# A change to a kernel

A Trainium2 kernel in Tile. Each change is traced through the code before it is run; then its result is given, and at the end why.

## The inputs

From the reference program:

~~~python
D_MODEL = 1024
BATCH = 1
SEQ = 1024
DEPTH = 1
CTX_LEN = 256
GRID_W = 64
N_MOD = 6
EPS = 1e-6
GLA_HEADS = 4
GLA_DK = 64
GLA_DV = 128
GLA_LR = 16
GLA_TAU = 16.0
GLA_CHUNK = 64
ML_HEADS = 4
ML_DH = 128
ML_CHUNK = 64
CONV_K = 3
N_GROUPS = 4
EXP_PER_GROUP = 8
N_EXPERTS = N_GROUPS * EXP_PER_GROUP
TOP_K = 2
D_EXPERT = 512
MOE_BLOCK = 128
GLA_QK_W = GLA_HEADS * GLA_DK
GLA_V_W = GLA_HEADS * GLA_DV
ML_W = ML_HEADS * ML_DH
MIX_W = GLA_V_W + ML_W
IN_SPLITS = (GLA_QK_W, GLA_QK_W, GLA_V_W, GLA_V_W, 2 * GLA_LR, 2 * ML_W, ML_W, ML_W, 2 * ML_HEADS, 2 * ML_HEADS)
IN_W = sum(IN_SPLITS)
MIX_WIDTH = 512
N_BRANCH = 4
MLA_HEADS = 8
QK_NOPE = 64
QK_ROPE = 32
V_HEAD = 64
Q_LORA = 384
KV_LORA = 256
ROPE_THETA = 10000.0
Q_BLOCK = 128
POOL_WINDOWS = (2, 4, 8, 16)
POOL_GROUP = MIX_WIDTH // 4
SSD_HEADS = 8
SSD_HEADDIM = 64
SSD_GROUPS = 2
SSD_STATE = 64
SSD_CHUNK = 128
CONV_WIDTH = 4
SSD_XBC = SSD_HEADS * SSD_HEADDIM + 2 * SSD_GROUPS * SSD_STATE
LRU_BLOCKS = 8
def setup_inputs(seed=0):
    out = dict(first_inputs(seed))
    for name, value in second_inputs(seed + 1).items():
        if name != "x":
            out[name + "_2"] = value
    return out
def setup_inputs(seed=0):
    import zlib
    import numpy as np
    out = dict(_drawn_inputs(seed))
    spreads = {}
    factors = {'ml_conv_b': 8.0,
     'ml_i_b': 8.0,
     'ml_norm_g': 3.014,
     'router_group_b': 3.49,
     'router_expert_b': 4.253,
     'q_norm_2': 8.0,
     'kv_norm_2': 8.0,
     'ssd_conv_b_2': 48.168,
     'ssd_d_2': 39.336,
     'lru_conv_b_2': 12.986,
     'lru_b_a_2': 200.0,
     'lru_b_i_2': 64.0,
     'g_ple_2': 200.0,
     'pool_scale_2': 5.961,
     'ssd_dt_bias_2': 64.0,
     'ssd_a_log_2': 8.0,
     'ssd_norm_2': 8.0,
     'lru_w_a_2': 2.925,
     'g_mlp_2': 3.628}
    for name, (base, spread) in spreads.items():
        noise = np.random.default_rng([zlib.crc32(name.encode()), seed]).standard_normal(out[name].shape)
        drawn = base * np.exp(spread * noise) if base else spread * noise
        out[name] = __import__('jax').numpy.asarray(drawn.astype(out[name].dtype))
    for name, factor in factors.items():
        out[name] = (out[name] * factor).astype(out[name].dtype)
    return out
~~~

## The kernel

This version passes the check below. Parts that the changes do not touch are left out, as marked.

~~~python
from contextlib import ExitStack
import numpy as np
import concourse.bass as bass
import concourse.tile as tile
from concourse import mybir
F32 = mybir.dt.float32
F32R = mybir.dt.float32r
BF16 = mybir.dt.bfloat16
I32 = mybir.dt.int32
AF = mybir.ActivationFunctionType
OP = mybir.AluOpType
AX = mybir.AxisListType
PSUM = bass.MemoryType.PSUM
EPS = 1e-6
NEG = -1e30
BLOCKS = ((128,) * 3 + (64,), (128,) * 2 + (64,), (128, 64)) + ((128,),) * 5 + ((64,),) * 10 + ((32,),) * 11 + ((64,), (32,), (32,))
# ... lines 17 to 23 stand in the diff
    v = np.asarray(v).reshape(-1)
    return v.reshape(-1, 128).T
def _ttile(w):
    k, m = w.shape
# ... lines 28 to 34 left out
def _layout(inp):
# ... lines 36 to 42 left out
    gq, gk, gv, gg, glr, mqk, mv, mo, mi, mf = np.split(
# ... lines 44 to 57 left out
    def put(name, a):
        CV[name] = (sum(c.shape[1] for c in cv), a.shape[1])
        cv.append(a)
# ... lines 61 to 84 left out
    cap = np.float32([sum(b) for b in BLOCKS] + [0] * 96)
    base = np.float32([128 * sum(len(b) for b in BLOCKS[:i]) for i in range(32)] + [0] * 96)
    number = p + 1e5 * np.maximum(p - (31 - FIXED), 0)
# ... lines 88 to 90 left out
    o["rtc"] = np.concatenate([np.stack([cap, base, 128 * NB - cap, p, number, 5000 + 2 * p], 1), token.reshape(128, 32),
                               np.tile(number[:32], (128, 1))], 1).astype(np.float32)
# ... lines 93 to 98 left out
    o["ew"] = np.concatenate([g["expert_w_in"][0], g["expert_w_out"][0]], 1).reshape(32, 12, 128, 1024)
# ... lines 100 to 102 left out
    c_q, c_kv, k_r, u_pool, z, xbc, dt, lru_g, lru_x, gates = np.split(G["w_in"], pts, axis=1)
# ... lines 104 to 110 left out
    for h in range(8):
        n, r = uq[:, h, :64], uq[:, h, 64:]
        rs = np.concatenate([r[:, 16:], r[:, :16]], 1)
        uqt.append(_ttile(np.concatenate([n, r, rs] if h % 2 == 0 else [r, rs, n], 1)))
# ... lines 115 to 120 left out
    for j, n in enumerate(("lru_w_a", "lru_w_i")):
# ... lines 122 to 135 left out
class Kern:
    def __init__(self, es, tc, I, O, taps):
# ... lines 138 to 140 left out
        self.dr = es.enter_context(tc.tile_pool(name="dram", bufs=1, space=bass.MemoryType.DRAM))
        self.n = 0
        self.consts()
    def pool(self, es, name, bufs, **k):
        return es.enter_context(self.tc.tile_pool(name=name, bufs=bufs, reuse_waits="tile", **k))
    def tap(self, name, src, view=None):
# ... lines 147 to 150 left out
        pool = es.enter_context(self.tc.tile_pool(name="ps", bufs=1, space=PSUM, reuse_waits="tile"))
# ... lines 152 to 154 left out
    def psum(self, tag="p", shape=(128, 512)):
        pool, n = self.bk[tag]
        return pool.tile(list(shape), F32, tag="b" + tag, name="p" + tag, bufs=n)
    def consts(self):
# ... lines 159 to 163 left out
        self.ident = cp.tile([128, 128], F32, name="ident")
        nc.vector.tensor_scalar(self.ident, it, 0.0, None, op0=OP.is_equal)
# ... lines 166 to 170 left out
        self.cle = cp.tile([128, 128], F32, name="cle")
        nc.vector.tensor_scalar(self.cle, it, 0.0, NEG, op0=OP.is_lt, op1=OP.mult)
# ... lines 173 to 185 left out
    def split(self, hi, lo, src, eng=None):
        self.nc.scalar.activation(hi, src, AF.Copy)
        (eng or self.nc.vector).tensor_tensor(lo, src, hi.bitcast(F32), op=OP.subtract)
# ... lines 189 to 197 left out
    def load_t(self, pl, src, kn=8, raw_bufs=2, bufs=2, tag="t"):
        raw = pl.tile([128, kn, 128], F32, tag=tag + "raw", name="traw", bufs=raw_bufs)
        self.nc.sync.dma_start(raw, src)
        hi = pl.tile([128, kn, 128], F32R, tag=tag + "hi", name="thi", bufs=bufs)
        lo = pl.tile([128, kn, 128], F32R, tag=tag + "lo", name="tlo", bufs=bufs)
        self.split(hi, lo, raw)
        return raw, hi, lo
    def proj_t(self, W, H, ntok, evac, kn=8, tag="d"):
        _, hi, lo = W
# ... lines 207 to 212 left out
    def load_n(self, pl, src, n=4, raw_bufs=3, bufs=6, rp=None, engs=()):
        out = []
        for i in range(n):
            raw = (rp or pl).tile([128, 2, 512], F32, tag="nraw", name="nraw", bufs=raw_bufs)
            self.nc.sync.dma_start(raw, src[i])
            hi = pl.tile([128, 2, 512], F32R, tag="nhi", name="nhi", bufs=bufs)
            lo = pl.tile([128, 2, 512], F32R, tag="nlo", name="nlo", bufs=bufs)
# ... lines 220 to 222 left out
    def tok_n(self, p, W, H, t, kn=8):
        s = slice(t * 128, t * 128 + 128)
        for k in range(kn):
            _, hi, lo = W[k // 2]
            self.mm3(p, (H[0][:, k, s], H[1][:, k, s]), (hi[:, k % 2], lo[:, k % 2]), k == 0, k == kn - 1)
    def bcast_load(self, dst, src, off, n):
        self.nc.sync.dma_start(dst, bass.AP(tensor=src.tensor, offset=src.offset + off, ap=[[0, dst.shape[0]], [1, n]]))
    def phase_a(self, keep):
# ... lines 231 to 245 left out
        with ExitStack() as es:
# ... lines 247 to 252 left out
            wp = self.pool(et, "wAT", 2)
            with ExitStack() as e2:
# ... lines 255 to 372 left out
                cs = tp.tile([128, 8, 256], F32, tag="ada", name="cs", bufs=5)
# ... lines 374 to 386 left out
            self.sm = kp.tile([72, 1280], F32, name="sm")
            sp = self.pool(et, "sAT", 2)
# ... lines 389 to 397 left out
            for j in range(8):
# ... lines 399 to 403 left out
                raw = sp.tile([128, 16, 64], F32, tag="craw", name="craw")
# ... lines 405 to 458 left out
            sp = self.pool(es, "sAN", 2)
            wp = self.pool(es, "wAN", 2)
# ... lines 461 to 463 left out
            for j in range(4):
                W = self.load_n(wp, I["wAN"][j], raw_bufs=1, bufs=5)
                if j < 2:
                    pcx = [self.psum() for _ in range(2)]
                    for k in range(8):
                        for t in range(2):
                            c = slice(t * 128, t * 128 + 128)
                            _, hi, lo = W[k // 2]
# ... lines 472 to 513 left out
        ps = self.psum()
# ... lines 515 to 539 left out
    def step(self, d, j):
# ... lines 541 to 581 left out
    def gla_prep(self, gp, p, d, qkf):
# ... lines 583 to 591 left out
        T = gp.tile([128, 8, 128], F32, tag=f"T{d}", name="T")
# ... lines 593 to 675 left out
        ps = self.psum()
# ... lines 677 to 701 left out
        ps = self.psum()
# ... lines 703 to 716 left out
        ps = self.psum()
# ... lines 718 to 766 left out
    def mlstm_out(self, pl, c, ip):
# ... lines 768 to 777 left out
        at = pl.tile([128, 4, 128], F32, tag="at", name="at", bufs=2)
# ... lines 779 to 781 left out
        for d in range(2):
            pu = self.psum("s")
# ... lines 784 to 787 left out
            D = pl.tile([128, 4, 128], F32, tag="D", name="D", bufs=2)
# ... lines 789 to 820 left out
        W = []
# ... lines 822 to 902 left out
    def first(self):
        nc, I = self.nc, self.I
        with ExitStack() as e1:
# ... lines 906 to 912 left out
                self.SM = self.pool(e1, "sm", 1).tile([128, 8, 8, 129], F32, name="SM", bufs=1)
# ... lines 914 to 937 left out
            with ExitStack() as e3:
# ... lines 939 to 941 left out
                wp = [self.pool(e3, f"wO{j}", 1, side="right") for j in range(3)]
# ... lines 943 to 960 left out
    def top2(self, pl, t):
# ... lines 962 to 964 left out
        def first(mx, at, vals):
# ... lines 966 to 972 left out
        V.scalar_tensor_tensor(g(e), o[:, :4, None].to_broadcast([128, 4, 8]), 1e30, g(self.L[:, t, 4:]), op0=OP.mult, op1=OP.add)
        first(m1, i1, e)
        V.tensor_scalar(o, fm, i1, None, op0=OP.is_equal)
        V.scalar_tensor_tensor(e, o, -3e30, e, op0=OP.mult, op1=OP.add)
        first(m2, i2, e)
        V.scalar_tensor_tensor(self.eM[:, t], fm, i2, o, op0=OP.is_equal, op1=OP.add)
        V.tensor_tensor(self.eC[:, t + 1], self.eC[:, t], self.eM[:, t], op=OP.add)
    def route(self, rp):
# ... lines 981 to 991 left out
        pc, pk, pr, pt = [self.psum() for _ in range(4)]
        nc.tensor.matmul(pc[:, :32], self.ones, C[:, 8], start=True, stop=True)
        nc.tensor.matmul(pc[:32, 32:33], C[:, 8], self.ones[:, :1], start=True, stop=True)
        be = lambda x: x[:, None, :].to_broadcast([128, 8, 32])
        oh = [T(128, 8, 32, tag=f"oh{j}") for j in range(2)]
        for j in range(2):
            V.tensor_tensor(oh[j], be(self.fm), self.top[:, 2 * j + 3, :, None].to_broadcast([128, 8, 32]), op=OP.is_equal)
# ... lines 999 to 1001 left out
        less, more, at, rc = T(32, 32), T(32, 32), T(32, 32), T(32, 1)
# ... lines 1003 to 1005 left out
        V.tensor_scalar(at, fo[:32, :32], rc, None, op0=OP.is_equal)
        nc.tensor.matmul(pk[:32, :32], self.ones[:32, :32], less, start=True, stop=True)
        nc.tensor.matmul(pk[:1, 32:64], part[:32], at, start=True, stop=True)
        rank = T(32, 32)
        V.tensor_scalar(rank, pk[:32, :32], part[:32], None, op0=OP.is_equal)
        self.ord = self.mk.tile([1, 32], I32, name="ord")
        V.tensor_copy(self.ord, pk[:1, 32:64])
        V.tensor_scalar(cnt, pc[:, :32], 127.0, None, op0=OP.add)
        for i, c in enumerate((capc, basec, novc)):
            tm = nc.tensor.matmul(pk[:, 64 + i * 32:96 + i * 32], c[:32].to_broadcast([32, 128]), rank, start=True, stop=True)
        pcap, pbase, pnov = [pk[:, 64 + i * 32:96 + i * 32] for i in range(3)]
        fl = lambda x: x.rearrange("p t e -> p (t e)")
        with self.tc.issue_after(tm.ins):
# ... lines 1019 to 1043 left out
        for j in range(2):
            E = P if j else V
            a, e, b = T(128, 8, 128, dt=BF16), T(128, 8, NT, dt=BF16, tag=f"oh{j}"), T(128, 8, 2, NT, dt=BF16)
            V.tensor_tensor(a, fo[:, None, :].to_broadcast([128, 8, 128]), row[:, :, j, None].to_broadcast([128, 8, 128]),
                            op=OP.is_equal)
            V.tensor_tensor(e, fo[:, None, :NT].to_broadcast([128, 8, NT]), blk[:, :, j, None].to_broadcast([128, 8, NT]),
                            op=OP.is_equal)
            E.tensor_tensor(b, e[:, :, None, :].to_broadcast([128, 8, 2, NT]),
                            tok[:, :, j, :, None].to_broadcast([128, 8, 2, NT]), op=OP.mult)
# ... lines 1053 to 1056 left out
        free = T(128, NT)
        V.tensor_scalar(free, pt[:, :NT], 0.0, big, op0=OP.is_equal, op1=OP.mult)
        V.scalar_tensor_tensor(free, pt[:, NT:2 * NT], 256.0, free, op0=OP.mult, op1=OP.add)
        V.scalar_tensor_tensor(self.tabf, pt[:, :NT], -1.0, free, op0=OP.add, op1=OP.add)
# ... lines 1061 to 1063 left out
        last = V.tensor_scalar(self.gidx, self.sidx, 1, None, op0=OP.arith_shift_right)
        with self.tc.issue_after(last.ins):
# ... lines 1066 to 1075 left out
            gm, _, m1, _, m2, _ = [self.top[:, i] for i in range(6)]
            ex, gs, e2, den = T(128, 8, 4), T(128, 8), T(128, 8), T(128, 8)
            V.tensor_tensor(ex, self.L[:, :, 0:4], gm[:, :, None].to_broadcast([128, 8, 4]), op=OP.subtract)
# ... lines 1079 to 1085 left out
            V.tensor_tensor(self.wt[:, :, 0], gs, den, op=OP.mult)
            V.tensor_tensor(self.wt[:, :, 1], self.wt[:, :, 0], e2, op=OP.mult)
        self.iof = fo[:, :NT]
    def gather(self, n, xg, g_idx, s_idx):
# ... lines 1090 to 1117 stand in the diff
            for i in range(4):
                k = q * 4 + i
# ... lines 1120 to 1143 stand in the diff
        self.scatter(128, y, s_idx)
    def block_packed(self, pl, W, xg, s_idx):
        nc = self.nc
        one = lambda shape, name, dt=F32R: pl.tile(shape, dt, tag=name, name=name, bufs=1)
        lo, hi = slice(0, 64), slice(64, 128)
        def packed(name, kn, src):
            pt = self.psum("y128")
            for i in range(kn):
                nc.tensor.transpose(pt[:, i * 64:i * 64 + 64], src[lo, i * 128:i * 128 + 128], self.ident[lo, lo])
            v = pt[:, :kn * 64].rearrange("p (i t) -> p i t", i=kn)
            x = one([128, kn, 128], name)
            self.split(x[:, :, lo], x[:, :, hi], v)
# ... lines 1156 to 1170 stand in the diff
        ga = one([128, 512], "ga", F32)[lo]
        for j in range(2):
# ... lines 1173 to 1180 stand in the diff
        for j in range(2):
            c = slice(j * 512, j * 512 + 512)
            whole(y[lo, c], p[j], y[lo, c])
        self.scatter(64, y, s_idx)
    def block_plain(self, pl, W, n, xg, s_idx, ps):
        nc = self.nc
# ... lines 1187 to 1192 stand in the diff
                k = q * 4 + i
                nc.tensor.transpose(pt[:, i * 128:i * 128 + n], xg[lo, k * 128:k * 128 + 128], self.ident[lo, lo])
            src = pt.rearrange("p (i t) -> p i t", i=4)[:, :, :n]
            if q:
# ... lines 1197 to 1224 stand in the diff
        self.scatter(n, y, s_idx)
    def block_small(self, pl, W, xg, s_idx, ps):
        nc = self.nc
        one = lambda shape, name: pl.tile(shape, F32, tag=name, name=name, bufs=1)
# ... lines 1229 to 1246 stand in the diff
            return o
        pg = self.psum("g" + ps)
        yield from products(pg, x, 0, 8)
        o, ga = halves(pg, "od"), one([128, 512], "ga")
# ... lines 1251 to 1262 stand in the diff
        for i in range(2):
            nc.vector.tensor_tensor(y[:, i * 512:i * 512 + 512], o[q[i]], py[q[i]], op=OP.add)
        self.scatter(n, y, s_idx)
# ... lines 1266 to 1278 stand in the diff
        return lambda c: self.I["ew"][bass.ds(v, 1), c].rearrange("o p f -> p (o f)")
# ... lines 1280 to 1287 stand in the diff
            xg = pl.tile([128, 1024], F32, name=f"xg{len(todo)}", bufs=1) if len(todo) < xgs else todo[len(todo) - xgs][1]
            if len(todo) < xgs:
                nc.gpsimd.memset(xg, 0.0)
            todo.append((n, xg, self.gidx[:n, b:b + 1], self.sidx[:n, b:b + 1]))
        for a in todo[:xgs]:
# ... lines 1293 to 1359 stand in the diff
                nc.gpsimd.memset(xg, 0.0)
                cnt = pl.tile([128, 1], F32, name="cnt")
                nc.vector.memset(cnt, float(NB))
                end = nc.values_load(self.nblk[0:1, 0:1], min_val=0, max_val=NT - NB)
                with tc.For_i(0, end, 1):
# ... lines 1365 to 1375 left out
                    si = pl.tile([128, 1], I32, tag="si", name="si", bufs=1)
                    nc.vector.tensor_copy(si, sv)
                    gi = pl.tile([128, 1], I32, tag="gi", name="gi", bufs=1)
                    nc.vector.tensor_scalar(gi, si, 1, None, op0=OP.arith_shift_right)
# ... lines 1380 to 1386 stand in the diff
        self.tap("wt", self.wt)
    def ple_up(self, pl):
        nc, I = self.nc, self.I
        self.pwd = self.dr.tile([1024, 1024], F32, name="pwd")
        def load(src):
            r = pl.tile([128, 2, 256], F32, tag="pr", name="pr", bufs=1)
            nc.sync.dma_start(r, src)
            return r
        for h in range(2):
            ph, pq = [pl.tile([128, 2, 512], F32R, tag=n, name=n, bufs=1) for n in ("ph", "pq")]
            for i in range(2):
                s = slice(i * 256, i * 256 + 256)
                t = h * 512 + i * 256
                self.split(ph[:, :, s], pq[:, :, s], load(I["pT"][:, :, t:t + 256].rearrange("k p t -> p k t")))
            for c in range(4):
                wh, wl = [pl.tile([128, 2, 256], F32R, tag=n, name=n, bufs=1) for n in ("wh", "wl")]
                s = slice(c % 2 * 256, c % 2 * 256 + 256)
                self.split(wh, wl, load(I["wple"][c // 2, 0, :, :, s]))
                for t in range(4):
# ... lines 1406 to 1413 left out
                    yield
    def to_T(self, src, t, H, gain, tag="p"):
        nc = self.nc
        s = slice(t * 128, t * 128 + 128)
        for q in range(2):
            pt = self.psum(tag)
            for i in range(4):
                k = q * 4 + i
                nc.tensor.transpose(pt[:, i * 128:i * 128 + 128], src[:, k * 128:k * 128 + 128], self.ident)
# ... lines 1423 to 1428 left out
    def rms(self, pl, src, scr, tag="rms"):
        nc = self.nc
        s1 = pl.tile([128, 1], F32, tag=tag, name="rms", bufs=3)
        nc.scalar.activation(scr, src, AF.Square, accum_out=s1)
        self.rsq(s1, s1, 1024)
        return s1
    def combine(self, p0, pl, H, tab):
        nc, I = self.nc, self.I
        self.x2d = self.dr.tile([1024, 1024], F32, name="x2d")
        self.zd = self.dr.tile([1024, 512], F32, name="zd")
        g2 = p0.tile([128, 1024], F32, name="g2", bufs=1)
        fg = p0.tile([128, 1024], F32, name="fg", bufs=1)
        first = []
        for t in range(8):
# ... lines 1443 to 1446 left out
            if t == 0:
                nc.sync.dma_start(x, self.x1d[rows])
                self.bcast_load(g2, self.md, 3 * 1024, 1024)
                self.bcast_load(fg, I["final_norm_g"], 0, 1024)
# ... lines 1451 to 1453 left out
            if t == 0:
                self.later = [ld.ins]
# ... lines 1456 to 1462 left out
            with ExitStack() as eo:
                for f in first:
                    eo.enter_context(self.tc.issue_after(f))
                E = nc.gpsimd if t > 1 else nc.vector
                for i, c in enumerate(parts):
# ... lines 1468 to 1480 left out
                pw = nc.gpsimd.tensor_tensor(r, r, self.nhalf[:, :2], op=OP.pow)
                b = pl.tile([128, 1024], F32, tag="cb", name="cb", bufs=2)
                ts = nc.vector.tensor_scalar(b, a, r[:, 1:2], None, op0=OP.mult)
            if t == 0:
                first = [ts.ins, pw.ins]
            self.to_T(b, t, H, "g_mix")
            if t == 2:
                self.later += [ts.ins, act.ins]
# ... lines 1489 to 1522 left out
    def mla_prep(self, H, tab):
# ... lines 1524 to 1526 left out
        with ExitStack() as es:
# ... lines 1528 to 1546 left out
            def latent(pl, j0, n, gain, name, d):
                hi = pl.tile([128, n, 1024], F32R, name=name + "h")
                lo = pl.tile([128, n, 1024], F32R, name=name + "l")
# ... lines 1550 to 1604 left out
        pl = self.pool(es, "att", 1)
# ... lines 1606 to 1671 left out
    def conv4(self, pl, raw, acc, w, i, bias):
        nc = self.nc
        nc.scalar.activation(acc, raw, AF.Identity, bias=bias, scale=self.col(w, i * 4 + 3))
        for k in (2, 1, 0):
            s = 3 - k
            nc.vector.scalar_tensor_tensor(acc[:, s:], raw[:, :1024 - s], self.col(w, i * 4 + k), acc[:, s:],
                                           op0=OP.mult, op1=OP.add)
    def pooling(self, H):
        nc, I = self.nc, self.I
        with ExitStack() as es:
            pl = self.pool(es, "pool", 1)
            wp = pl.tile([128, 4, 128], F32, name="wp")
            nc.sync.dma_start(wp, I["wpool"])
# ... lines 1685 to 1689 left out
            for g in range(4):
# ... lines 1691 to 1695 left out
                src = u
                for s in range(g + 1):
                    d = 1 << s
                    o = pl.tile([128, 1024], F32, tag=f"w{s % 2}", name="ws", bufs=2)
                    nc.vector.tensor_tensor(o[:, d:], src[:, d:], src[:, :1024 - d], op=OP.add)
                    nc.vector.tensor_copy(o[:, :d], src[:, :d])
                    src = o
                d_ = pl.tile([128, 1024], F32, tag="d", name="d", bufs=2)
                nc.vector.scalar_tensor_tensor(d_[:, w:], src[:, w:], 1.0 / w, u[:, w:], op0=OP.mult, op1=OP.subtract)
                nc.vector.tensor_tensor(d_[:, :w], src[:, :w], tf[:, :w], op=OP.mult)
                nc.vector.tensor_tensor(d_[:, :w], d_[:, :w], u[:, :w], op=OP.subtract)
                y = pl.tile([128, 1024], F32, tag="y", name="y", bufs=2)
                for h in range(2):
                    p = self.psum()
                    nc.tensor.matmul(p, wp[:, g], d_[:, h * 512:h * 512 + 512], start=True, stop=True)
                    nc.scalar.activation(y[:, h * 512:h * 512 + 512], p, AF.Copy, scale=self.col("pool_scale", g))
                nc.sync.dma_start(self.yd[1][:, g], y)
    def softplus(self, pl, out, z, tag, neg=False):
# ... lines 1714 to 1730 left out
    def lru(self, H):
        nc, I = self.nc, self.I
        with ExitStack() as es:
# ... lines 1734 to 1739 left out
            for j in range(4):
                raw = pl.tile([128, 1024], F32, tag="lraw", name="lraw", bufs=2)
                def ev(h, p):
                    nc.scalar.activation(raw[:, h * 512:h * 512 + 512], p, AF.Copy)
                self.proj_t(self.tile2(12 + j), H, 1024, ev)
                xc = pl.tile([128, 1024], F32, tag="lxc", name="lxc", bufs=2)
                self.conv4(pl, raw, xc, "lcw", j, self.col("lru_conv_b", j))
# ... lines 1747 to 1773 left out
    def ssd(self, H):
        nc, I = self.nc, self.I
        with ExitStack() as es:
# ... lines 1777 to 1780 left out
            for j in range(6):
                raw = pl.tile([128, 1024], F32, tag="sraw", name="sraw", bufs=2)
                def ev(h, p):
                    nc.scalar.activation(raw[:, h * 512:h * 512 + 512], p, AF.Copy)
                self.proj_t(self.tile2(6 + j), H, 1024, ev)
                self.conv4(pl, raw, xT[:, j], "scw", j, self.col("ssd_conv_b", j))
# ... lines 1787 to 1790 left out
            nc.vector.tensor_scalar(dt, dt, rv[:64, 2:3], None, op0=OP.add)
            R = pl.tile([64, 2, 128], F32, name="R")
            self.softplus(pl, R[:, 0], dt, "ssp")
            ah = pl.tile([64, 1], F32, name="ah")
# ... lines 1795 to 1800 stand in the diff
            nc.tensor.transpose(ps[:1, 128:192], R[:, 1, 127:128], self.ident[:64, :64])
            dtc = pl.tile([128, 64], F32, name="dtc")
            nac = pl.tile([128, 64], F32, name="nac")
            eac = pl.tile([128, 64], F32, name="eac")
            ar = pl.tile([1, 64], F32, name="ar")
            nc.vector.tensor_copy(dtc, ps[:, 0:64])
            nc.vector.tensor_scalar(nac, ps[:, 64:128], -1.0, None, op0=OP.mult)
# ... lines 1808 to 1812 left out
            nc.vector.tensor_tensor(dec, nac, pb[:, :64], op=OP.add)
# ... lines 1814 to 1820 left out
            self.bcast_load(db, I["ssd_d"], 0, 8)
# ... lines 1822 to 1825 left out
            for c in range(8):
# ... lines 1827 to 1830 left out
                for i in range(4):
                    nc.tensor.transpose(px[:, i * 128:i * 128 + 128], xT[:, i, s], self.ident)
                nc.tensor.transpose(pB[:, :128], xT[:, 4, s], self.ident)
# ... lines 1834 to 1836 left out
                nc.scalar.activation(bn, pB[:, :128], AF.Copy)
                col = lambda t: t[:, c:64:8, None].to_broadcast([128, 8, 64])
                xd = pl.tile([128, 512], F32, tag="xd", name="xd", bufs=2)
                xe = pl.tile([128, 512], F32, tag="xe", name="xe", bufs=2)
# ... lines 1841 to 1856 stand in the diff
                for g in range(2):
                    r = slice(g * 64, g * 64 + 64)
                    pc = self.psum()
                    nc.tensor.matmul(pc[:, :128], xT[r, 4, s], xT[r, 5, s], start=True, stop=True)
                    nc.vector.tensor_tensor(D[:, g * 4:g * 4 + 4], D[:, g * 4:g * 4 + 4],
                                            pc[:, None, :128].to_broadcast([128, 4, 128]), op=OP.mult)
                    if c:
                        p = self.psum()
                        nc.tensor.matmul(p[:, :256], xT[r, 5, s], S[r], start=True, stop=True)
                        yo.append(p)
                for h in range(8):
                    nc.tensor.matmul(py[:, h * 64:h * 64 + 64], D[:, h], xd[:, h * 64:h * 64 + 64], start=True, stop=True)
                y = pl.tile([128, 512], F32, tag="sy", name="sy", bufs=2)
                nc.vector.tensor_tensor(h8(y), h8(xn), db[:, :, None].to_broadcast([128, 8, 64]), op=OP.mult)
                nc.vector.tensor_tensor(y, y, py, op=OP.add)
                if c:
                    t = pl.tile([128, 512], F32, tag="st", name="st", bufs=1)
                    for g in range(2):
                        nc.vector.tensor_tensor(h8(t)[:, g * 4:g * 4 + 4], yo[g][:, :256].rearrange("p (h d) -> p h d", h=4),
                                                eac[:, g * 32 + c:g * 32 + c + 25:8, None].to_broadcast([128, 4, 64]), op=OP.mult)
                    nc.vector.tensor_tensor(y, y, t, op=OP.add)
                if c < 7:
# ... lines 1879 to 1885 left out
                    else:
                        nc.vector.tensor_tensor(Sn.rearrange("p (h d) -> p h d", h=4), S.rearrange("p (h d) -> p h d", h=4),
                                                dS[:, :, c:c + 1].to_broadcast([128, 4, 64]), op=OP.mult)
# ... lines 1889 to 1897 left out
                for i in range(4):
                    nc.tensor.transpose(pt[:, i * 128:i * 128 + 128], y[:, i * 128:i * 128 + 128], self.ident)
                nc.vector.tensor_tensor(yt, pt.rearrange("p (i t) -> p i t", i=4),
                                        self.col("ssd_norm", 0, 4)[:, :, None].to_broadcast([128, 4, 128]), op=OP.mult)
                nc.sync.dma_start(self.yd[2][:, :, s], yt)
    def gates(self, H, fill):
        nc = self.nc
        for n, b in enumerate((1, 3, 2, 0)):
            for j in range(8):
# ... lines 1907 to 1911 left out
                if n * 8 + j > 20:
                    for _ in range(2):
                        next(fill, None)
    def merge(self, M):
        nc, I = self.nc, self.I
        with ExitStack() as es:
            pls = [self.pool(es, f"merge{i}", 1) for i in range(2)]
            for n, b in enumerate((1, 3, 2, 0)):
# ... lines 1920 to 1922 left out
                for i in range(4):
                    yr = pls[0].tile([128, 1024], F32, tag="yr", name="yr", bufs=2)
                    nc.sync.dma_start(yr, self.yd[b][:, i])
                    self.split(yh[:, i], yl[:, i], yr)
                for j in range(8):
                    sg = []
                    for h in range(2):
                        sg.append(pls[0].tile([128, 512], F32, tag="sg", name="sg", bufs=3))
# ... lines 1931 to 1943 left out
        pl = self.pool(es, "out2", 1)
# ... lines 1945 to 1961 left out
    def ff(self, es, pools, H, X):
        nc, I = self.nc, self.I
        pl = self.pool(es, "ff", 1)
        pools.append(pl)
        for g in range(16):
# ... lines 1967 to 1969 left out
            for i in range(2):
                raw = pl.tile([128, 1024], F32, tag="fraw", name="fraw", bufs=2)
                nc.sync.dma_start(raw, I["ff2"][g, :, i])
                hi = pl.tile([128, 1024], F32R, tag="fhi", name="fhi", bufs=3)
                lo = pl.tile([128, 1024], F32R, tag="flo", name="flo", bufs=3)
# ... lines 1975 to 1996 left out
        W = [self.load_n(p, I["wpg"][j], raw_bufs=1, bufs=4, rp=p1) for j, p in enumerate((p1, p2))]
# ... lines 1998 to 2031 left out
    def second(self):
# ... lines 2033 to 2036 left out
        with ExitStack() as e1:
# ... lines 2038 to 2064 left out
            with ExitStack() as e2:
                wp = self.pool(e2, "wO2", 1, side="right")
# ... lines 2067 to 2109 left out
~~~

## The check

Each version is built for the chip and then run in the instruction-level simulator with its race detector on. The run must end, and the outputs must be finite and agree with the reference within bounds. A version can fail by a data race, a semaphore race, a deadlock, NaN or inf, wrong values, a read of memory that it has not written, or a refusal by the build. The simulator fills memory that was never written with NaN and refuses most reads of bytes that still belong to an earlier tile. Tile gives a tile its slot at its first write; tiles of one tag take their slots in the order in which the code first writes them, while other ready work may be reordered; a deadlock over slots is found when the kernel is built.

## Change 1, to the kernel above

~~~diff
--- before.py
+++ after.py
@@ -17,7 +17,10 @@
 FIXED = 3
 NB = sum(len(b) for b in BLOCKS)
 NT = 64
-MANY = (30, 29, 3, 4, 0, 5, 1, 6, 2, 7)
+MANY = (30, 29, 0, 1, 2, 3, 4, 5, 6, 7)
+FEW = (31,) + tuple(range(8, 29))
+PLACES = {"ew": 10, "ehi": 12, "elo": 16}
+TWELFTH, LANDING = 1.45, 1.5
 FIRST = (8, 10, 0, 12, 14, 4, -1, 1, 5, -2, 2, 6, 3, 7)
 DVQ = (2, 6)
 def _cols(v):
@@ -1090,28 +1093,17 @@
         self.nc.gpsimd.indirect_dma_start(out=xg[:n], out_offset=None, in_=self.h2d,
                                           in_offset=bass.IndirectOffsetOnAxis(ap=g_idx, axis=0),
                                           bounds_check=1023, oob_is_err=False)
-    def weights(self, pl, src):
-        have = {}
-        def W(c):
-            if c not in have:
-                raw = pl.tile([128, 1024], F32, tag="eraw", name="eraw", bufs=4)
-                self.nc.scalar.dma_start(raw, src(c))
-                hi = pl.tile([128, 1024], F32R, tag="ehi", name="ehi", bufs=12)
-                lo = pl.tile([128, 1024], F32R, tag="elo", name="elo", bufs=12)
-                self.split(hi, lo, raw)
-                have[c] = hi, lo
-            return have[c]
-        return W
     def early_weights(self, pl, src):
         W = []
         for c in range(12):
             tag = ("ehi", "elo")[c % 2]
-            W.append(pl.tile([128, 1024], F32, tag=tag, name=tag, bufs=12))
+            W.append(pl.tile([128, 1024], F32, tag=tag, name=tag, bufs=PLACES[tag]))
             self.nc.sync.dma_start(W[c], src(c))
-        return W.__getitem__
+        return W
     def block(self, pl, W, xg, s_idx):
         nc = self.nc
         one = lambda shape, name, dt=F32R: pl.tile(shape, dt, tag=name, name=name, bufs=1)
+        yield 0.9, 2.2, ()
         xh, xl = one([128, 8, 128], "xh"), one([128, 8, 128], "xl")
         for q in range(2):
             pt = self.psum("y128")
@@ -1120,24 +1112,23 @@
                 nc.tensor.transpose(pt[:, i * 128:i * 128 + 128], xg[:, k * 128:k * 128 + 128], self.ident)
             s = slice(q * 4, q * 4 + 4)
             self.split(xh[:, s], xl[:, s], pt.rearrange("p (i t) -> p i t", i=4))
-        yield
         pg, pu = self.psum("g128"), self.psum("g128")
         for k in range(8):
+            yield 1.37, 2.2 * (k == 7), (k,)
             self.pair((pg, pu), (xh[:, k], xl[:, k]), W(k), k == 0, k == 7)
-            yield
         ga = one([128, 512], "ga", F32)
         nc.scalar.activation(ga, pg, AF.Silu)
         nc.vector.tensor_tensor(ga, ga, pu, op=OP.mult)
+        yield 0.44, 1.6, ()
         pt = self.psum("y128")
         for i in range(4):
             nc.tensor.transpose(pt[:, i * 128:i * 128 + 128], ga[:, i * 128:i * 128 + 128], self.ident)
         ah, al = one([128, 4, 128], "ah"), one([128, 4, 128], "al")
         self.split(ah, al, pt.rearrange("p (i t) -> p i t", i=4))
-        yield
         py = [self.psum("y128") for _ in range(2)]
         for k in range(4):
+            yield 1.37, 0, (8 + k,)
             self.pair(py, (ah[:, k], al[:, k]), W(8 + k), k == 0, k == 3)
-            yield
         y = one([128, 1024], "ey", F32)
         nc.scalar.activation(y[:, :512], py[0], AF.Copy)
         nc.vector.tensor_copy(y[:, 512:], py[1])
@@ -1156,15 +1147,15 @@
             return x
         def products(p, x, k0, kn):
             for k in range(kn):
+                yield 0.92, 4.2 * (k0 + k == 7), (k0 + k,)
                 for i, w in enumerate(W(k0 + k)):
                     for j in range(2):
                         nc.tensor.matmul(p[j], x[:, k], w[:, j * 512:j * 512 + 512], start=k + i == 0, stop=k == kn - 1 and i == 1)
-                yield
         def whole(out, p, t):
             nc.scalar.activation(t, p[hi], AF.Copy)
             nc.vector.tensor_tensor(out, t, p[lo], op=OP.add)
+        yield 0.6, 1.6, ()
         x = packed("xh", 8, xg)
-        yield
         p = [self.psum("g128") for _ in range(2)]
         yield from products(p, x, 0, 8)
         g = one([64, 2, 512], "xl", F32)
@@ -1173,8 +1164,8 @@
             whole(g[:, j], p[j], g[:, j])
         nc.scalar.activation(ga, g[:, 0], AF.Silu)
         nc.vector.tensor_tensor(ga, ga, g[:, 1], op=OP.mult)
+        yield 0.3, 1.6, ()
         a = packed("ah", 4, ga)
-        yield
         p = [self.psum("y128") for _ in range(2)]
         yield from products(p, a, 8, 4)
         y = one([128, 1024], "ey", F32)
@@ -1187,6 +1178,7 @@
         one = lambda shape, name: pl.tile(shape, F32, tag=name, name=name, bufs=1)
         lo, hi = slice(0, n), slice(n % 128, n % 128 + n)
         x = one([128, 8, n], "xh")
+        yield 0.95, 1.5, ()
         for q in range(2):
             pt = self.psum("y" + ps)
             for i in range(4):
@@ -1197,28 +1189,27 @@
                 nc.vector.tensor_copy(x[:, 4:], src)
             else:
                 nc.scalar.activation(x[:, :4], src, AF.Copy)
-        yield
         pg, pu = self.psum("g" + ps), self.psum("g" + ps)
         for k in range(8):
+            yield 0.88, 2.0 * (k == 7), (k,)
             w = W(k)
             nc.tensor.matmul(pg[lo], x[:, k], w[:, :512], start=k == 0, stop=k == 7)
             nc.tensor.matmul(pu[hi], x[:, k], w[:, 512:], start=k == 0, stop=k == 7)
-            yield
         ga = one([128, 512], "ga")
         nc.scalar.activation(ga[hi], pg[lo], AF.Silu)
         nc.vector.tensor_tensor(ga[hi], ga[hi], pu[hi], op=OP.mult)
+        yield 0.44, 1.2, ()
         pt = self.psum("y" + ps)
         for i in range(4):
             nc.tensor.transpose(pt[:, i * 128:i * 128 + n], ga[hi, i * 128:i * 128 + 128], self.ident[hi, hi])
         a = one([128, 4, n], "ah")
         nc.vector.tensor_copy(a, pt.rearrange("p (i t) -> p i t", i=4)[:, :, :n])
-        yield
         py = [self.psum("y" + ps) for _ in range(2)]
         for k in range(4):
+            yield 0.88, 0, (8 + k,)
             w = W(8 + k)
             nc.tensor.matmul(py[0][lo], a[:, k], w[:, :512], start=k == 0, stop=k == 3)
             nc.tensor.matmul(py[1][hi], a[:, k], w[:, 512:], start=k == 0, stop=k == 3)
-            yield
         y = one([n, 1024], "ey")
         nc.scalar.activation(y[:, :512], py[0][lo], AF.Copy)
         nc.vector.tensor_copy(y[:, 512:], py[1][hi])
@@ -1229,18 +1220,18 @@
         q = [slice(i * 32, i * 32 + 32) for i in range(4)]
         n, m = 32, slice(0, 64)
         x = one([128, 8, n], "xh")
+        yield 0.45, 1.2, ()
         pt = self.psum("y" + ps)
         for k in range(8):
             nc.tensor.transpose(pt[:, k * n:k * n + n], xg[:n, k * 128:k * 128 + 128], self.ident[:n, :n])
         nc.scalar.activation(x, pt[:, :8 * n].rearrange("p (k t) -> p k t", k=8), AF.Copy)
-        yield 1
         def products(p, v, k0, kn):
             for k in range(0, kn, 2):
+                yield 0.88, 3.5 * (k0 + k == 6), (k0 + k, k0 + k + 1)
                 w = [W(k0 + k), W(k0 + k + 1)]
                 for j in range(4):
                     nc.tensor.matmul(p[q[j]], v[:, k + j // 2], w[j // 2][:, j % 2 * 512:j % 2 * 512 + 512], start=k == 0,
                                      stop=k == kn - 2)
-                yield 2
         def halves(p, tag):
             o = one([64, 512], tag)
             nc.scalar.activation(o, p[64:], AF.Copy)
@@ -1251,12 +1242,12 @@
         nc.vector.tensor_tensor(o, o, pg[m], op=OP.add)
         nc.scalar.activation(ga[q[1]], o[q[0]], AF.Silu)
         nc.vector.tensor_tensor(ga[q[1]], ga[q[1]], o[q[1]], op=OP.mult)
+        yield 0.25, 1.0, ()
         pt = self.psum("y" + ps)
         for i in range(4):
             nc.tensor.transpose(pt[:, i * n:i * n + n], ga[q[1], i * 128:i * 128 + 128], self.ident[q[1], q[1]])
         a = one([128, 4, n], "ah")
         nc.vector.tensor_copy(a, pt[:, :4 * n].rearrange("p (i t) -> p i t", i=4))
-        yield 1
         py = self.psum("g" + ps)
         yield from products(py, a, 8, 4)
         o, y = halves(py, "od"), one([n, 1024], "ey")
@@ -1266,13 +1257,6 @@
     def scatter(self, n, y, s_idx):
         self.nc.gpsimd.indirect_dma_start(out=self.y2d, out_offset=bass.IndirectOffsetOnAxis(ap=s_idx, axis=0),
                                           in_=y[:n], in_offset=None, bounds_check=2047, oob_is_err=False)
-    def plain_weights(self, pl, src, bufs, ahead=0):
-        def load(c):
-            w = pl.tile([128, 1024], F32, tag="ew", name="ew", bufs=bufs)
-            self.nc.sync.dma_start(w, src(c))
-            return w
-        have = [load(c) for c in range(ahead)]
-        return lambda c: have[c] if c < ahead else load(c)
     def expert(self, v):
         if isinstance(v, int):
             return lambda c: self.I["ew"][v, c]
@@ -1280,8 +1264,8 @@
     def place(self, i):
         if i >= 32 - FIXED:
             return i
-        return (self.nc.scalar if i < 8 else self.nc.sync).value_load(self.ord[0:1, i:i + 1], min_val=0, max_val=31)
-    def blocks(self, pl, xgs, order, load, ps, pace):
+        return self.nc.sync.value_load(self.ord[0:1, i:i + 1], min_val=0, max_val=31)
+    def blocks(self, pl, xgs, order, W, ps):
         nc, todo = self.nc, []
         for i, j in order:
             b, n = sum(len(r) for r in BLOCKS[:i]) + j, BLOCKS[i][j]
@@ -1293,67 +1277,109 @@
             self.gather(*a)
         for u, (i, j) in enumerate(order):
             n, xg, _, s_idx = todo[u]
-            if j == 0:
-                W = load(i)
+            w = lambda c, i=i: W[i, c]
             if n == 32:
-                steps = self.block_small(pl, W, xg, s_idx, ps)
+                steps = self.block_small(pl, w, xg, s_idx, ps)
             elif i < 8:
-                steps = self.block(pl, W, xg, s_idx) if n == 128 else self.block_packed(pl, W, xg, s_idx)
+                steps = self.block(pl, w, xg, s_idx) if n == 128 else self.block_packed(pl, w, xg, s_idx)
             else:
-                steps = self.block_plain(pl, W, n, xg, s_idx, ps)
-            for w in steps:
-                yield (w or 1) * pace(i, j)
-            if u + xgs < len(todo):
-                self.gather(*todo[u + xgs])
+                steps = self.block_plain(pl, w, n, xg, s_idx, ps)
+            for k, step in enumerate(steps):
+                if k == 1 and u + xgs < len(todo):
+                    self.gather(*todo[u + xgs])
+                yield step + (i, j == len(BLOCKS[i]) - 1)
+    def run_experts(self, streams, orders, W, pools):
+        nc, tc = self.nc, self.tc
+        cur = nc.cur_bb.bb
+        first = len(cur.instructions)
+        number, src = {}, lambda i, c: number[i](c)
+        queue = [[(i, c) for i in o for c in range(12) if (i, c) not in W] for o in orders]
+        there = {k: 0.0 for k in W}
+        room = [PLACES["elo"] - 12, 0]
+        his, raws = [], []
+        t, bus, cut, ready = 0.0, 0.0, 0.0, [0.0, 0.0]
+        def load(s):
+            nonlocal bus
+            if not queue[s]:
+                return
+            i, c = queue[s].pop(0)
+            if i not in number:
+                number[i] = self.expert(self.place(i))
+            if s:
+                w = W[i, c] = pools[1].tile([128, 1024], F32, tag="ew", name="ew", bufs=PLACES["ew"])
+                nc.sync.dma_start(w, src(i, c))
+            else:
+                w = pools[0].tile([128, 1024], F32R, tag="elo", name="elo", bufs=PLACES["elo"])
+                nc.sync.dma_start(w, src(i, c).bitcast(F32R))
+            bus = max(t, bus) + TWELFTH
+            if s:
+                there[i, c] = bus + LANDING
+            else:
+                raws.append((i, c, w, bus + LANDING))
+        def splits(now):
+            nonlocal cut
+            while raws and his and max(raws[0][3], his[0], cut) <= now:
+                i, c, lo, at = raws.pop(0)
+                cut = max(at, his.pop(0), cut) + 1.3
+                hi = pools[0].tile([128, 1024], F32R, tag="ehi", name="ehi", bufs=PLACES["ehi"])
+                self.split(hi, lo, lo.bitcast(F32))
+                W[i, c] = hi, lo
+                there[i, c] = cut + 1.3
+        for _ in range(room[0]):
+            load(0)
+        steps = [next(s, None) for s in streams]
+        while any(steps):
+            splits(t)
+            at = [max([t, ready[s]] + [there.get((p[3], c), 1e9) for c in p[2]]) if p else 1e9 for s, p in enumerate(steps)]
+            s = int(at[1] <= at[0] + 0.05)
+            if at[s] > t + 0.25:
+                t += 0.2
+                continue
+            length, pause, cs, i, last = steps[s]
+            t = max(t, at[s]) + length
+            ready[s] = t + pause
+            steps[s] = next(streams[s], None)
+            for c in cs if last else ():
+                early = i >= 8 and s == 0
+                if s == 1:
+                    load(1)
+                elif early and c % 2 == 0:
+                    his.append(t)
+                else:
+                    if not early:
+                        his.append(t)
+                    load(0)
+        assert not raws and not queue[0] and not queue[1]
+        before = {}
+        for ins in cur.instructions[first:]:
+            if ins.engine in before:
+                tc.add_manual_dep(ins, before[ins.engine], mybir.DependencyInfo(mybir.DependencyClass.NoSync, mybir.DependencyReason.DATA),
+                                  reason="order of the experts")
+            before[ins.engine] = ins.name
     def moe(self):
         nc, I, tc = self.nc, self.I, self.tc
         self.y2d = self.dr.tile([2048, 1024], F32, name="y2d")
         with ExitStack() as es:
             with ExitStack() as e1:
                 sp = self.pool(e1, "ews", 1)
-                W = {31: self.plain_weights(sp, self.expert(31), 10, 10)}
+                W = {}
+                for c in range(PLACES["ew"]):
+                    W[31, c] = sp.tile([128, 1024], F32, tag="ew", name="ew", bufs=PLACES["ew"])
+                    nc.sync.dma_start(W[31, c], self.expert(31)(c))
                 sm = self.pool(e1, "m64", 1)
                 wp = self.pool(e1, "ewt", 1)
                 with ExitStack() as e2:
                     self.banks(e2, p=4)
                     self.route(self.pool(e2, "route", 1))
                     for e in (30, 29):
-                        W[e] = self.early_weights(wp, self.expert(e))
+                        W.update({(e, c): w for c, w in enumerate(self.early_weights(wp, self.expert(e)))})
                 pl = self.pool(e1, "m128", 1)
                 self.banks(es, g128=2, y128=2, g64=2, y64=2)
                 self.tap("sidx", self.sidx)
                 self.tap("ord", self.ord)
-                def load(i):
-                    if i in W:
-                        return W[i]
-                    src = self.expert(self.place(i))
-                    return self.weights(wp, src) if i < 8 else self.plain_weights(sp, src, 10)
-                def pace(i, j):
-                    return 0.8 if i >= 8 else 1.7 if j == 0 else 1.56 if BLOCKS[i][j] == 128 else 1.08
-                idle, t = [], 0.0
-                for i in MANY:
-                    for j in range(len(BLOCKS[i])):
-                        if j or i >= 8:
-                            idle.append((t, t + 14 * pace(i, j)))
-                        t += 14 * pace(i, j)
-                left = {n: [i for i in range(8, 29) if BLOCKS[i] == (n,)] for n in (32, 64)}
-                order = [31]
-                while left[32] or left[64]:
-                    a = 14.0 * len(order)
-                    free = sum(max(0.0, min(e, a + 14) - max(s, a)) for s, e in idle)
-                    n = 32 if free > 7 else 64
-                    order.append((left[n] or left[96 - n]).pop(0))
-                streams = [self.blocks(pl, 1, [(i, j) for i in MANY for j in range(len(BLOCKS[i]))], load, "128", pace),
-                           self.blocks(sm, 2, [(i, 0) for i in order], load, "64", lambda i, j: 1.0)]
-                time = [0.0, 0.0]
-                while streams:
-                    i = time.index(min(time))
-                    step = next(streams[i], None)
-                    if step is None:
-                        streams.pop(i)
-                        time.pop(i)
-                    else:
-                        time[i] += step
+                streams = [self.blocks(pl, 1, [(i, j) for i in MANY for j in range(len(BLOCKS[i]))], W, "128"),
+                           self.blocks(sm, 2, [(i, 0) for i in FEW], W, "64")]
+                self.run_experts(streams, (MANY, FEW), W, (wp, sp))
             with ExitStack() as e2:
                 pl = self.pool(e2, "over", 1)
                 xg = pl.tile([128, 1024], F32, name="xg", bufs=1)
@@ -1380,7 +1406,12 @@
                     nc.vector.tensor_scalar(cnt, cnt, 1.0, None, op0=OP.add)
                     v = nc.sync.value_load(ei[0:1, 0:1], min_val=0, max_val=31)
                     self.gather(128, xg, gi, si)
-                    for _ in self.block_plain(pl, self.plain_weights(pl, self.expert(v), 4), 128, xg, si, "128"):
+                    def load(c):
+                        w = pl.tile([128, 1024], F32, tag="ew", name="ew", bufs=4)
+                        nc.sync.dma_start(w, src(c))
+                        return w
+                    src = self.expert(v)
+                    for _ in self.block_plain(pl, load, 128, xg, si, "128"):
                         pass
         self.rt_es.close()
         self.tap("y2", self.y2d)
@@ -1795,6 +1826,9 @@
             nc.scalar.activation(ah, rv[:64, 3:4], AF.Exp)
             nc.vector.tensor_scalar(dt, R[:, 0], ah, -1.0, op0=OP.mult, op1=OP.mult)
             nc.vector.tensor_tensor_scan(R[:, 1], self.ones[:64], dt, 0.0, op0=OP.mult, op1=OP.add)
+            rd = self.dr.tile([8, 8, 128], F32, name="rd")
+            for h in range(8):
+                nc.sync.dma_start(rd[:, h], R[h * 8:h * 8 + 8, 1])
             ps = self.psum()
             for i in range(2):
                 nc.tensor.transpose(ps[:, i * 64:i * 64 + 64], R[:, i], self.ident[:64, :64])
@@ -1841,16 +1875,10 @@
                 nc.vector.tensor_tensor(h8(xd), h8(xn), col(dtc), op=OP.mult)
                 nc.vector.tensor_tensor(h8(xe), h8(xn), col(dec), op=OP.mult)
                 D = pl.tile([128, 8, 128], F32, tag="D", name="D", bufs=2)
-                for q in range(2):
-                    pu = self.psum()
-                    for i in range(4):
-                        r = (q * 4 + i) * 8 + c
-                        nc.tensor.matmul(pu[:, i * 128:i * 128 + 128], self.ident[:64, r:r + 1].to_broadcast([64, 128]), R[:, 1],
-                                         start=True, stop=True)
-                    for i in range(4):
-                        r = (q * 4 + i) * 8 + c
-                        nc.vector.scalar_tensor_tensor(D[:, q * 4 + i], pu[:, i * 128:i * 128 + 128], nac[:, r:r + 1], self.cle,
-                                                       op0=OP.add, op1=OP.min)
+                self.bcast_load(D.rearrange("p h t -> p (h t)"), rd, c * 1024, 1024)
+                for i in range(8):
+                    r = i * 8 + c
+                    nc.vector.scalar_tensor_tensor(D[:, i], D[:, i], nac[:, r:r + 1], self.cle, op0=OP.add, op1=OP.min)
                 nc.scalar.activation(D, D, AF.Exp)
                 py = self.psum()
                 yo = []
~~~

### Trace

1. The hunks in order.
- Constants: `MANY` reordered, `FEW`, `PLACES = {"ew": 10, "ehi": 12, "elo": 16}`, two timing constants.
- `weights` is removed with tag `eraw` (4 slots) and `plain_weights` is removed; `early_weights` returns a list.
- `block`, `block_packed`, `block_plain`, `block_small`: each yield moves in front of its step and carries (length, pause, chunks).
- `place`: every `value_load` is on sync.
- `blocks`: weights come from `W[i, c]`, and the next gather is issued at `k == 1`.
- `run_experts`: new; loads `ew` and `elo` by sync DMA, splits into `ehi`, and adds NoSync edges per engine.
- `moe`: 10 preloads of expert 31, the new driver, and a local `load` in the overflow loop.
- `ssd`: DRAM tile `rd [8, 8, 128]`, eight stores, and a broadcast load into `D` replacing matmuls into `pu`.

2. Space. Before, pool `ewt` held `eraw` 4 + `ehi` 12 + `elo` 12 = 28 slots of 4096 bytes. Now it holds 12 + 16 = 28. `ew` stays at 10. There is no growth. `rd` is in DRAM, 32 KiB.

3. Do the early tiles fit their tags? Experts 30 and 29 each write six `ehi` tiles (even c) and six `elo` tiles (odd c), so 12 and 12. `room = [PLACES["elo"] - 12, 0]` gives four more `elo` slots, loaded at once: (0,0) to (0,3). 12 + 4 = 16, exactly the slots.

4. Can slots deadlock in stream 0? After expert 30 or 29 uses chunk c, even c runs `his.append(t)` and odd c runs `load(0)`, matching the tags. Two experts free 12 `ehi` and load 12 more `elo`: 16 `elo` in flight. `splits` emits at most 12 `ehi`, the 12 chunks of expert 0. Expert 0 has blocks 128, 128, 128, 64. Only the last block frees (`cs if last`), and its 12 chunks are all resident. Each freed chunk then gives one `his` and one load. Middle trip: expert 3, `(128,)`, frees chunk k as it goes. The queue holds 8 × 12 = 96 loads; 4 + 12 + 80 are issued before expert 7 starts, and later calls return on an empty queue. `his` totals 12 + 96, enough for 96 splits.

5. Stream 1: `W[31, 0..9]` are resident and the queue starts (31,10), (31,11), (8,0). Expert 31 is a 32-row block and uses chunks 0 and 1, then `load(1)` runs twice, supplying 10 and 11. Each later use frees one slot after its matmuls have been emitted. `FEW` has 22 experts, 264 chunks, 254 of them queued, and 264 uses request them. The final assertion holds for both queues.

6. Can the host loop spin? Both `at` values are 1e9 only when chunks are unsplit or streams are finished. `t += 0.2` then advances `splits(t)`, and step 4 shows `his` is not starved. It ends.

7. Is `W[i, c]` read before it is set? The generator resumes only when `there[i, c]` is at most `t + 0.25`, and `there` is written after `W` in both branches. The matmuls stand after the yield, so the read follows.

8. Does the gather at `k == 1` overwrite `xg` too early? With `xgs` = 1 the next gather writes the same tile. In `block`, both q trips of transposes sit between the first and second yield. `block_plain`, `packed("xh", 8, xg)` and the eight transposes of `block_small` do too. All readers are emitted before the gather, so the tracked WAR dependency covers it.

9. The NoSync chain runs from each instruction to the previous one on its engine. Emission places every slot's readers before its next writer, so the edges agree with the data edges and form no cycle from the printed lines.

10. `ssd`: `rd[:, h]` takes `R[h * 8:h * 8 + 8, 1]`, so element (c, h, t) holds row h·8+c. The load at offset `c * 1024` gives h·128+t along the row, as the removed matmul with `r = (q * 4 + i) * 8 + c` gave. For c = 7 it ends at 8192, the tensor's size. The source repeats by step 0, which a source may do; the destination is a whole F32 `D`. The in-place vector op reads and writes the same elements. The removed `pu` PSUM tiles leave no reader.

11. New operand: `w = pools[0].tile([128, 1024], F32R, tag="elo", ...)` followed by `nc.sync.dma_start(w, src(i, c).bitcast(F32R))`. Is this legal on the sync queue? Before, `self.nc.scalar.dma_start(raw, src(c))` wrote an F32 `raw`, and the F32R tiles `hi` and `lo` of `weights` were written only by `split`. The printed `load_t`, `load_n` and `ff` code likewise lands in F32. Under the Trainium skill's "DMA: Bandwidth & Descriptors", a casting DMA is for GpSimd's software path only, enforced at build time. It adds that a float32r source is read as float32, so a float32r destination always counts as a cast.

12. Does the `.bitcast(F32R)` on the source close that? By the same statement the source is taken as float32 whatever it is labelled, while `w` remains float32r. The dtypes differ and the queue is SP, a hardware path. Nothing at the call views `w` as F32; `lo.bitcast(F32)` appears only later, in `self.split(hi, lo, lo.bitcast(F32))`. The line is reached on the first trip, at `for _ in range(room[0]): load(0)`, for (0,0).

13. The split itself: ScalarE copies raw to `hi`, then VectorE computes `lo` = raw − `hi` in place at identical addresses. That is sound in values and ordered by tile tracking. The overflow `load` reads `src`, bound before the loop calls it. The early DMAs go to F32 tiles and are legal.

14. Weighing: slot counts, chunk order, gather placement and the `ssd` layout all close. The one fault is the hardware-queue DMA into a float32r tile. It is independent of schedule and met while the kernel is built, before any simulation. The forecast is a refusal by the build, with the remaining doubt being whether the builder treats equal float32r labels as no cast.

Verdict before the run: the build refuses it (chance of passing: 35 in 100).

### Result

The version was refused by the build.

~~~text
ValueError: only gpsimd can initiate dmas that cast (dtypes that differ, or float32r to float32r), but attempted to cast in_=AP(tensor=DRamTensorHandle(name='in_ew', shape=VecI64([32, 12, 128, 1024]), dtype=dt.float32r, base_partition=0, manual_sbuf_range=None, manual_base_name=None, donated_from=None), offset=RuntimeValue(val=BinaryOp(left=RuntimeValue(val=RegisterHandle(name="SP_tmp_load_ord_6289_6446", engine=SP), min_val=0, max_val=31, guaranteed_mod_val=0, out_of_modulus=1), right=RuntimeValue(val=1572864, min_val=1572864, max_val=1572864, guaranteed_mod_val=0, out_of_modulus=1572864), op=mult), min_val=0, max_val=48758784, guaranteed_mod_val=0, out_of_modulus=1572864), ap=[[1024, 128], [1, 1024]], const_val=None, runtime_checks=(), dep_tracking_offset=None) to out=AP(tensor=Tile(name='elo_6455', shape=VecI64([128, 1024]), dtype=dt.float32r, base_partition=0, manual_sbuf_range=None,
  line 2122, in _build: K.moe()
  line 1382, in moe: self.run_experts(streams, (MANY, FEW), W, (wp, sp))
  line 1329, in run_experts: load(0)
  line 1313, in load: nc.sync.dma_start(w, src(i, c).bitcast(F32R))
~~~

## Trying a fix

Steps 11 and 12 found this fault: `in_ew` and `elo_6455` both read `float32r`, and line 1313 issues the copy from sync. The message settles step 14's doubt, since equal labels still cast. Both sides of this DMA need F32; `w` stays F32R for the matmuls.

~~~diff
--- before.py
+++ after.py
@@ -1311,5 +1311,5 @@
             else:
                 w = pools[0].tile([128, 1024], F32R, tag="elo", name="elo", bufs=PLACES["elo"])
-                nc.sync.dma_start(w, src(i, c).bitcast(F32R))
+                nc.sync.dma_start(w.bitcast(F32), src(i, c))
             bus = max(t, bus) + TWELFTH
             if s:
~~~

The DMA now copies F32 to F32 over the same 4096 bytes per partition, so no cast remains. `split` already reads this tile through `lo.bitcast(F32)` and writes it as F32R. Slot counts stay at 16 and 12. The risks are a first write made through a bitcast view and faults hidden until now: the NoSync chains, slot waits, registers of the many sync value loads, or the `rd` load. The recounted order favours a pass. Chance of passing: 72 in 100.

The patched version was refused by the build.

~~~text
DOES NOT COMPILE: [INTERNAL_ERROR] [NCC_INLA001] Unhandled exception with message: === BIR verification failed ===
Reason: Instruction output is consumed by FP32r matmult I-6929 but is not rounded to FP32r
Instruction: I-6456
Opcode: DMACopy
Instruction Source: (DMACopy: I-6456)Source Kernel "kernel:"File "kernel.py",line 1313
Output index: 0
Argument AP:
Access Pattern: [[1024,128],[1,1024]]
Offset: 0
Memory Location: {elo_6455}@SB<0,148416>(128x4096)#Internal DebugInfo: <elo_6455||[128, 1024]>
[cut]
~~~

### A second try, on top of the first

The first cause was right and the cast refusal is gone, but the patch fell short. The new message names DMACopy I-6456, line 1313, as an output in `elo_6455`, which FP32r matmul I-6929 consumes. `w` has two writers: the DMA, which rounds nothing, and VectorE's in-place subtract in `split`. The verifier counts both, although the subtract overwrites the bytes. The change set this off by making landing and operand one tile. The DMA needs an F32 tile of its own, as the removed `weights` had; a view of `w` leaves the location shared, and a rounding DMA would destroy the low part. The four extra `elo` places become four `eraw` places: 4 + 12 + 12 = 28. A split then frees a raw and issues the next load; used chunks free `ehi` and `elo` pairs, for experts 30 and 29 once per odd chunk.

~~~diff
--- before.py
+++ after.py
@@ -20,5 +20,5 @@
 MANY = (30, 29, 0, 1, 2, 3, 4, 5, 6, 7)
 FEW = (31,) + tuple(range(8, 29))
-PLACES = {"ew": 10, "ehi": 12, "elo": 16}
+PLACES = {"ew": 10, "eraw": 4, "ehi": 12, "elo": 12}
 TWELFTH, LANDING = 1.45, 1.5
 FIRST = (8, 10, 0, 12, 14, 4, -1, 1, 5, -2, 2, 6, 3, 7)
@@ -1296,5 +1296,5 @@
         queue = [[(i, c) for i in o for c in range(12) if (i, c) not in W] for o in orders]
         there = {k: 0.0 for k in W}
-        room = [PLACES["elo"] - 12, 0]
+        room = [PLACES["eraw"], 0]
         his, raws = [], []
         t, bus, cut, ready = 0.0, 0.0, 0.0, [0.0, 0.0]
@@ -1310,6 +1310,6 @@
                 nc.sync.dma_start(w, src(i, c))
             else:
-                w = pools[0].tile([128, 1024], F32R, tag="elo", name="elo", bufs=PLACES["elo"])
-                nc.sync.dma_start(w.bitcast(F32), src(i, c))
+                w = pools[0].tile([128, 1024], F32, tag="eraw", name="eraw", bufs=PLACES["eraw"])
+                nc.sync.dma_start(w, src(i, c))
             bus = max(t, bus) + TWELFTH
             if s:
@@ -1320,10 +1320,12 @@
             nonlocal cut
             while raws and his and max(raws[0][3], his[0], cut) <= now:
-                i, c, lo, at = raws.pop(0)
+                i, c, raw, at = raws.pop(0)
                 cut = max(at, his.pop(0), cut) + 1.3
                 hi = pools[0].tile([128, 1024], F32R, tag="ehi", name="ehi", bufs=PLACES["ehi"])
-                self.split(hi, lo, lo.bitcast(F32))
+                lo = pools[0].tile([128, 1024], F32R, tag="elo", name="elo", bufs=PLACES["elo"])
+                self.split(hi, lo, raw)
                 W[i, c] = hi, lo
                 there[i, c] = cut + 1.3
+                load(0)
         for _ in range(room[0]):
             load(0)
@@ -1341,13 +1343,8 @@
             steps[s] = next(streams[s], None)
             for c in cs if last else ():
-                early = i >= 8 and s == 0
                 if s == 1:
                     load(1)
-                elif early and c % 2 == 0:
+                elif i < 8 or c % 2:
                     his.append(t)
-                else:
-                    if not early:
-                        his.append(t)
-                    load(0)
         assert not raws and not queue[0] and not queue[1]
         before = {}
~~~

Each FP32r operand from `run_experts` is now written only by `split`, while the DMA fills an F32 tile. Experts 30 and 29 free 12 pairs, enough for expert 0; its last block frees 12 for the next. Four loads plus one per split drain the queue of 96, and each reader is emitted before its slot's next writer. Space stays at 28 slots. The risk is a fault behind the verifier: a race around the `rd` load or the NoSync order in simulation. Chance of passing: 77 in 100.

The patched version passed the check.

The pass confirms that landing in F32 `eraw` tiles satisfies both build rules, and the patched version was not run on a chip. The patch cures the fault for the check. It gives up up to 16 `elo` loads in flight, since four raws now wait for splits, and frees the early places in pairs. The NoSync chains, sync value loads and `rd` path stay and passed within the whole, but no run tested them alone.

## Why change 1 failed

Two build rules decide the case. The first is the one that the trace took from the Trainium skill's "DMA: Bandwidth & Descriptors": a casting DMA is for gpsimd's software path, and a float32r destination always casts. `nc.sync` is a hardware path, so matching labels on both sides do not help.

The first try's run showed the second: a DMA from a kernel input that writes the tile of an FP32r matmul's operand must be rounded to FP32r. A DMA through an F32 view of the F32R tile leaves an unrounded write in that tile, and the later in-place subtract does not excuse it.

Before the change, the removed `weights` kept both rules. Its DMA on the scalar queue filled an F32 `eraw` tile, and only `split` wrote the F32R tiles `hi` and `lo`.

On a chip. The build refuses this version, so no program exists and nothing reaches a chip.

The trace in hindsight. Steps 11 and 12 decided it. Step 11 also placed the fault correctly against the old F32 `raw` landing. Recounted: 28 slots before and after, 96 queued loads in stream 0, 254 in stream 1, and an `rd` of 8192 elements. The first result settles the doubt left in step 14, whether equal float32r labels escape the rule; the message names that very case as a cast. Step 13 holds for values and ordering; the unrounded write that the verifier refused is a separate matter, reported for the first try's DMA through an F32 view. The closures of the gather order, the `ew` slots and the `ssd` layout fit the patched version, which passed with those lines as the change left them. The 16 `elo` slots of steps 3 and 4 stood in the first try, which reached the verifier with no deadlock reported, but they were never simulated; the patched version has 12.

To carry over. When a change drops a float32 staging tile and loads by DMA directly into a float32r tile, check the issuing queue: on sync or scalar the build refuses it, and a `.bitcast` of the source to float32r does not help. Nor does a float32 view of the destination when the source is a kernel input, as `in_ew` is here, and an FP32r matmul consumes that tile: the DMA's write is not rounded. Keep a separate float32 landing tile and count its slots.
